# A change to a kernel

A Trainium2 kernel in Tile for eight cores. Each change is traced through the code before it is run; then its result is given, and at the end why.

## The inputs

From the reference program:

~~~python
D_MODEL = 1024
BATCH = 1
SEQ = 1024
DEPTH = 1
N_MIXERS = 2
EPS = 1e-6
GDN_QK_HEADS = 8
GDN_V_HEADS = 16
GDN_HEAD_DIM = 128
GDN_CONV = 4
GDN_CHUNK = 64
GDN_QK_W = GDN_QK_HEADS * GDN_HEAD_DIM
GDN_V_W = GDN_V_HEADS * GDN_HEAD_DIM
GDN_CONV_W = 2 * GDN_QK_W + GDN_V_W
GDN_IN = GDN_CONV_W + GDN_V_W + 2 * GDN_V_HEADS
NSA_HEADS = 16
NSA_GROUPS = 4
NSA_HPG = NSA_HEADS // NSA_GROUPS
NSA_HEAD_DIM = 64
NSA_CMP_LEN = 32
NSA_CMP_STRIDE = 16
NSA_SLC_LEN = 64
NSA_TOP_K = 8
NSA_WINDOW = 512
NSA_QBLOCK = 128
NSA_Q_W = NSA_HEADS * NSA_HEAD_DIM
NSA_KV_W = NSA_GROUPS * NSA_HEAD_DIM
NSA_IN = 2 * NSA_Q_W + 6 * NSA_KV_W + 3 * NSA_HEADS
REL_BUCKETS = 32
REL_MAX_DIST = 128
NEG_INF = -1e30
kernel_name = 'hybrid_gdn_nsa_adaln'
_drawn_inputs = setup_float32
def setup_float32(seed: int = 0) -> dict:
    key = jax.random.key(0)
    ks = jax.random.split(key, 20)
    n_a = (DEPTH + N_MIXERS - 1) // N_MIXERS
    n_b = DEPTH // N_MIXERS
    nrm = lambda k, shape, scale: jax.random.normal(k, shape, jnp.float32) * scale
    dt = jnp.exp(jax.random.uniform(ks[7], (n_a, GDN_V_HEADS), jnp.float32, math.log(1e-3), math.log(1e-1)))
    return {
        'x': nrm(ks[0], (BATCH, SEQ, D_MODEL), 1.0),
        'c': nrm(ks[1], (BATCH, D_MODEL), 1.0),
        'ada_w': nrm(ks[2], (DEPTH, D_MODEL, 3 * D_MODEL), D_MODEL ** -0.5),
        'ada_b': nrm(ks[3], (DEPTH, 3 * D_MODEL), 0.01),
        'norm_g': 1.0 + nrm(ks[4], (DEPTH, D_MODEL), 0.05),
        'gdn_w_in': nrm(ks[5], (n_a, D_MODEL, GDN_IN), D_MODEL ** -0.5),
        'gdn_conv_w': nrm(ks[6], (n_a, GDN_CONV, GDN_CONV_W), GDN_CONV ** -0.5),
        'gdn_a_log': jnp.log(jax.random.uniform(ks[8], (n_a, GDN_V_HEADS), jnp.float32, 1.0, 16.0)),
        'gdn_dt_bias': dt + jnp.log(-jnp.expm1(-dt)),
        'gdn_norm_w': 1.0 + nrm(ks[9], (n_a, GDN_HEAD_DIM), 0.05),
        'gdn_w_out': nrm(ks[10], (n_a, GDN_V_W, D_MODEL), GDN_V_W ** -0.5),
        'nsa_w_in': nrm(ks[11], (n_b, D_MODEL, NSA_IN), D_MODEL ** -0.5),
        'nsa_cmp_pos': nrm(ks[12], (n_b, 2, NSA_CMP_LEN, NSA_HEAD_DIM), 0.1),
        'nsa_cmp_w1': nrm(ks[13], (n_b, 2, NSA_CMP_LEN * NSA_HEAD_DIM, NSA_HEAD_DIM), (NSA_CMP_LEN * NSA_HEAD_DIM) ** -0.5),
        'nsa_cmp_w2': nrm(ks[14], (n_b, 2, NSA_HEAD_DIM, NSA_HEAD_DIM), NSA_HEAD_DIM ** -0.5),
        'nsa_w_out': nrm(ks[15], (n_b, NSA_Q_W, D_MODEL), NSA_Q_W ** -0.5),
        'rel_bias': nrm(ks[16], (REL_BUCKETS, NSA_HEADS), 0.5),
        'final_g': 1.0 + nrm(ks[17], (D_MODEL,), 0.05),
    }
def setup_float32(seed=0):
    import zlib
    import numpy as np
    out = dict(_drawn_inputs(seed))
    spreads = {}
    factors = {'ada_b': 5.087}
    for name, (base, spread) in spreads.items():
        noise = np.random.default_rng([zlib.crc32(name.encode()), seed]).standard_normal(out[name].shape)
        drawn = base * np.exp(spread * noise) if base else spread * noise
        out[name] = jnp.asarray(drawn.astype(out[name].dtype))
    for name, factor in factors.items():
        out[name] = (out[name] * factor).astype(out[name].dtype)
    return out
def setup_inputs():
    return {k: jnp.asarray(v).astype(jnp.bfloat16) for k, v in setup_float32(0).items()}
~~~

## The kernel

This version passes the check below.

~~~python
import concourse.bass as bass
import concourse.tile as tile
from concourse import mybir
from concourse.kernels.custom_comms.mesh import tile_mesh_allgather_device, tile_mesh_alltoall_device
BF = mybir.dt.bfloat16
F16 = mybir.dt.float16
F = mybir.dt.float32
ALU = mybir.AluOpType
AF = mybir.ActivationFunctionType
CORES = ("core_a", "core_b", "hbm")
GROUPS = [list(range(8))]
PIECES = [(0, 256), (256, 256), (512, 256), (768, 256)]
NQ = 4
EPS = 1e-6
def input_shard_spec():
    return {"ada_w": (None, None, CORES), "ada_b": (None, CORES)}
def kernel(tc, ins, outs):
    nc = tc.nc
    V, A, P, T = nc.vector, nc.scalar, nc.gpsimd, nc.tensor
    PE = []
    off = 0
    for s, n in PIECES:
        PE.append((s, n, n // 8, off))
        off += n // 8
    with (
        tc.sbuf_pool(name="const", bufs=1) as cp,
        tc.sbuf_pool(name="work", bufs=2) as wp,
        tc.psum_pool(name="ps", bufs=2) as pp,
        tc.psum_pool(name="ps1", bufs=1) as p1,
    ):
        def run(*gens):
            gens = [g_ if isinstance(g_, tuple) else (g_, 1) for g_ in gens]
            while gens:
                for item in list(gens):
                    for _ in range(item[1]):
                        if next(item[0], 0) == 0:
                            gens.remove(item)
                            break
        def chain(*gens):
            for g_ in gens:
                yield from g_
        def mmt(name="mm"):
            return pp.tile([128, 512], F, name=name, tag="mm")
        def gt(name="g"):
            return p1.tile([128, 512], F, name=name, tag="g")
        misc = p1.tile([128, 512], F, name="misc")
        def sct(w, n):
            if w == "B":
                return misc[:, 0:256]
            return p1.tile([128, n], F, name="sc" + w, tag="sc" + w)
        def ivx():
            return misc[:, 256:512]
        def tpt(name="tp"):
            return tpm
        tpm = p1.tile([128, 1024], BF, name="tpm")
        def ivt(q):
            return p1.tile([128, 512], F, name="iv", tag=f"iv{q % 2}")
        x = ins["x"][0]
        st = cp.tile([19, 128], BF, name="st")
        st2 = cp.tile([25, 128], BF, name="st2")
        ada = cp.tile([128, 8, 384], BF, name="ada")
        nc.scalar.dma_start(out=ada[:], in_=ins["ada_w"][0].rearrange("(k p) c -> p k c", p=128))
        pid = nc.sync.partition_id()
        nc.scalar.dma_start(out=st[0:8, :], in_=ins["c"][0].rearrange("(k p) -> k p", p=128))
        nc.scalar.dma_start(out=st[16:19, :], in_=ins["ada_b"][0].rearrange("(k p) -> k p", p=128))
        nc.scalar.dma_start(out=st[8:16, :], in_=ins["norm_g"][0].rearrange("(k p) -> k p", p=128))
        xs = cp.tile([128, 1024], BF, name="xs")
        for (s, n, tk, o) in PE:
            nc.sync.dma_start(out=xs[o:o + tk, :], in_=x[bass.ds(pid * tk + s, tk), :])
        W = cp.tile([128, 8, 772], BF, name="W")
        win = ins["gdn_w_in"][0].rearrange("(k p) c -> p k c", p=128)
        cw = ins["gdn_conv_w"][0]
        nc.sync.dma_start(out=W[:, :, 128:256], in_=win[:, :, bass.ds(pid * 128 + 1024, 128)])
        nc.sync.dma_start(out=W[:, :, 0:128], in_=win[:, :, bass.ds(pid * 128, 128)])
        nc.sync.dma_start(out=st2[12:16, :], in_=cw[:, bass.ds(pid * 128 + 1024, 128)])
        nc.sync.dma_start(out=st2[8:12, :], in_=cw[:, bass.ds(pid * 128, 128)])
        nc.sync.dma_start(out=W[:, :, 256:512], in_=win[:, :, bass.ds(pid * 256 + 2048, 256)])
        nc.sync.dma_start(out=st2[16:20, :], in_=cw[:, bass.ds(pid * 256 + 2048, 128)])
        nc.sync.dma_start(out=st2[20:24, :], in_=cw[:, bass.ds(pid * 256 + 2176, 128)])
        nc.sync.dma_start(out=st2[24:25, :], in_=ins["gdn_norm_w"][:, :])
        nc.sync.dma_start(out=st2[0:8, :], in_=ins["final_g"][:].rearrange("(k p) -> k p", p=128))
        with nc.allow_non_contiguous_dma(reason="four columns"):
            nc.sync.dma_start(out=W[:, :, 768:770], in_=win[:, :, bass.ds(pid * 2 + 6144, 2)])
            nc.sync.dma_start(out=W[:, :, 770:772], in_=win[:, :, bass.ds(pid * 2 + 6160, 2)])
        al = cp.tile([128, 4], BF, name="al")
        nc.sync.dma_start(out=al[:, 0:2], in_=ins["gdn_a_log"][0:1, bass.ds(pid * 2, 2)].broadcast_to([128, 2]))
        nc.sync.dma_start(out=al[:, 2:4], in_=ins["gdn_dt_bias"][0:1, bass.ds(pid * 2, 2)].broadcast_to([128, 2]))
        nc.sync.dma_start(out=W[:, :, 512:768], in_=win[:, :, bass.ds(pid * 256 + 4096, 256)])
        WO = cp.tile([128, 16, 1024], BF, name="WO")
        wov = ins["gdn_w_out"][0].rearrange("(k p) c -> p k c", p=128)
        ident = cp.tile([128, 128], BF, name="ident")
        ones = cp.tile([128, 128], BF, name="ones")
        nones = cp.tile([128, 128], BF, name="nones")
        tri = cp.tile([128, 128], BF, name="tri")
        onesf = cp.tile([128, 128], F, name="onesf")
        trif = cp.tile([128, 128], F, name="trif")
        mQ = cp.tile([128, 4, 128], BF, name="mQ")
        mA = cp.tile([128, 4, 128], BF, name="mA")
        nhalf = cp.tile([128, 16], F, name="nhalf")
        V.memset(ones[:], 1.0)
        V.memset(nones[:], -1.0)
        V.memset(onesf[:], 1.0)
        V.memset(nhalf[:], -0.5)
        P.affine_select(out=ident[:], in_=ones[:], pattern=[[-1, 128]], base=0, channel_multiplier=1,
                        compare_op=ALU.is_equal, fill=0.0)
        P.affine_select(out=tri[:], in_=ones[:], pattern=[[1, 128]], base=0, channel_multiplier=-1,
                        compare_op=ALU.is_ge, fill=0.0)
        P.affine_select(out=trif[:], in_=onesf[:], pattern=[[1, 128]], base=0, channel_multiplier=-1,
                        compare_op=ALU.is_ge, fill=0.0)
        V.memset(mQ[:], 0.0)
        V.memset(mA[:], 0.0)
        P.affine_select(out=mQ[:], in_=mQ[:], pattern=[[0, 4], [1, 128]], base=0, channel_multiplier=-1,
                        compare_op=ALU.is_ge, fill=-1e30)
        P.affine_select(out=mA[:], in_=mA[:], pattern=[[0, 4], [-1, 128]], base=0, channel_multiplier=1,
                        compare_op=ALU.is_gt, fill=-1e30)
        id64 = cp.tile([128, 4, 64], F16, name="id64")
        masks = cp.tile([128, 3, 64], F16, name="masks")
        bms = []
        for w in (16, 32, 64):
            bm = wp.tile([128, 128 // w, w], BF, name=f"bm{w}", bufs=1)
            P.affine_select(out=bm[:], in_=ones[:].rearrange("p (a b) -> p a b", b=w), pattern=[[-w, 128 // w], [0, w]],
                            base=0, channel_multiplier=1, compare_op=ALU.is_ge, fill=0.0)
            P.affine_select(out=bm[:], in_=bm[:], pattern=[[w, 128 // w], [0, w]], base=w - 1,
                            channel_multiplier=-1, compare_op=ALU.is_ge, fill=0.0)
            bms.append(bm[:].rearrange("p a b -> p (a b)"))
        bs = wp.tile([128, 128], BF, name="bs", bufs=1)
        P.affine_select(out=bs[:], in_=bms[0], pattern=[[-1, 128]], base=0, channel_multiplier=1,
                        compare_op=ALU.is_gt, fill=0.0)
        V.tensor_tensor(out=id64[:, 0, :], in0=ident[:, 0:64], in1=ident[:, 64:128], op=ALU.add)
        V.tensor_copy(id64[:, 1:4, :], id64[:, 0:1, :].broadcast_to([128, 3, 64]))
        for i in range(3):
            V.tensor_tensor(out=masks[:, i, :], in0=bms[i][:, 0:64], in1=bms[i][:, 64:128], op=ALU.add)
        for i in (2, 1):
            V.tensor_tensor(out=masks[:, i, :], in0=masks[:, i, :], in1=masks[:, i - 1, :], op=ALU.subtract)
        V.tensor_tensor(out=masks[:, 0, :], in0=bs[:, 0:64], in1=bs[:, 64:128], op=ALU.add)
        sel = cp.tile([128, 4], F, name="sel")
        V.tensor_tensor(out=sel[:], in0=ident[:, 28:32], in1=ident[:, 60:64], op=ALU.add)
        for j in (2, 3):
            V.tensor_tensor(out=sel[:], in0=sel[:], in1=ident[:, 32 * j + 28:32 * j + 32], op=ALU.add)
        tp = tpt()
        T.transpose(tp[:, 0:19], st[:], ident[0:19, 0:19])
        cs = cp.tile([128, 19], F, name="cs")
        V.tensor_copy(cs[:], tp[:, 0:19])
        ct = cp.tile([128, 8], F, name="ct")
        A.activation(ct[:], cs[:, 0:8], AF.Tanh, scale=0.5)
        cond = cp.tile([128, 8], BF, name="cond")
        V.scalar_tensor_tensor(out=cond[:], in0=ct[:], scalar=1.0, in1=cs[:, 0:8], op0=ALU.add, op1=ALU.mult)
        pm = mmt("pm")
        for j in range(3):
            for k in range(8):
                T.matmul(pm[:, j:j + 1], ada[:, k, j * 128:(j + 1) * 128], cond[:, k:k + 1],
                         start=(k == 0), stop=(k == 7))
        modl = cp.tile([128, 3], F, name="modl")
        V.scalar_tensor_tensor(out=modl[:], in0=pm[:, 0:3], scalar=0.5, in1=cs[:, 16:19], op0=ALU.mult, op1=ALU.add)
        mod8 = cp.tile([128, 8, 3], F, name="mod8")
        tile_mesh_allgather_device(tc, mod8[:], modl[:], "R p f -> S p R f", replica_groups=GROUPS)
        sqj = wp.tile([128, 1024], BF, name="sqj", bufs=1)
        xss = cp.tile([128, 1], F, name="xss")
        A.activation(sqj[:], xs[:], AF.Square, accum_out=xss[:])
        xms = cp.tile([128, 1], F, name="xms")
        V.tensor_scalar(out=xms[:], in0=xss[:], scalar1=1.0 / 1024, scalar2=EPS, op0=ALU.mult, op1=ALU.add)
        xr = cp.tile([128, 1], F, name="xr")
        P.tensor_tensor(out=xr[:], in0=xms[:], in1=nhalf[:, 0:1], op=ALU.pow)
        xn = wp.tile([128, 1024], BF, name="xn", bufs=1)
        V.tensor_scalar(out=xn[:], in0=xs[:], scalar1=xr[:], scalar2=None, op0=ALU.mult)
        modf = mod8[:].rearrange("p r j -> p (r j)")
        gs = cp.tile([128, 8], F, name="gs")
        V.scalar_tensor_tensor(out=gs[:], in0=modf[:, 8:16], scalar=1.0, in1=cs[:, 8:16], op0=ALU.add, op1=ALU.mult)
        xl = [cp.tile([128, 8, 32], BF, name=f"xl{q}") for q in range(NQ)]
        tp = tpt()
        for k in range(8):
            T.transpose(tp[:, k * 128:(k + 1) * 128], xn[:, k * 128:(k + 1) * 128], ident[:])
        pwm = mmt("pwm")
        for i in range(12):
            T.matmul(pwm[:], xn[:, 0:128], xn[:, 0:512], start=True, stop=True)
        tpq = tp[:].rearrange("p (k q t) -> p q k t", k=8, q=4)
        for q in range(NQ):
            xm = wp.tile([128, 8, 32], F, name="xm")
            V.tensor_tensor(out=xm[:], in0=tpq[:, q], in1=gs[:].unsqueeze(2).broadcast_to([128, 8, 32]), op=ALU.mult)
            V.tensor_tensor(out=xl[q][:], in0=xm[:], in1=modf[:, 0:8].unsqueeze(2).broadcast_to([128, 8, 32]), op=ALU.add)
        evall = cp.tile([128, NQ, 2048], BF, name="evall")
        ev = [evall[:, q, :].rearrange("p (r k t) -> p r k t", r=8, k=8) for q in range(NQ)]
        with tc.collective(replica_groups=GROUPS, shared_outs=[evall[:, q, :] for q in range(NQ)], sems=NQ) as cc:
            for q in range(NQ):
                cc.remote_dma_broadcast_einops(evall[:, q, :].rearrange("p (r f) -> p r f", r=8),
                                               xl[q][:].rearrange("p k t -> p (k t)"),
                                               remote_sem=cc.sems[q], repeat="R p f -> S p R f")
            for q in range(NQ):
                cc.wait_inc(cc.sems[q], 16, acquire=[evall[:, q, :]])
        for g in range(4):
            V.tensor_copy(WO[0:1, g * 4, 0:1], ev[NQ - 1][0:1, 0, 0, 0:1])
            nc.sync.dma_start(out=WO[:, g * 4:g * 4 + 4, :], in_=wov[:, g * 4:g * 4 + 4, :])
        tp = tpt()
        T.transpose(tp[:, 0:25], st2[:], ident[0:25, 0:25])
        cs2 = cp.tile([128, 25], F, name="cs2")
        V.tensor_copy(cs2[:], tp[:, 0:25])
        cd = cp.tile([128, 16, 128], BF, name="cd")
        for i in range(16):
            V.tensor_scalar(out=cd[:, i, :], in0=ident[:], scalar1=cs2[:, 8 + i:9 + i], scalar2=None, op0=ALU.mult)
        nw = cp.tile([128, 1], F, name="nw")
        V.tensor_scalar(out=nw[:], in0=cs2[:, 24:25], scalar1=0.5, scalar2=None, op0=ALU.mult)
        xT = cp.tile([128, 8, 128], BF, name="xT")
        tp = tpt()
        for k in range(8):
            T.transpose(tp[:, k * 128:(k + 1) * 128], xs[:, k * 128:(k + 1) * 128], ident[:])
        A.copy(xT[:].rearrange("p k i -> p (k i)"), tp[:])
        halo = [None]
        qkv = cp.tile([128, 4, 1024], BF, name="qkv")
        zs = cp.tile([128, 2, 1024], BF, name="zs")
        Ub, T64b = [], []
        for i in range(NQ):
            u = cp.tile([128, 4, 128], F16, name=f"U{i}")
            P.memset(u[:], 0.0)
            Ub.append(u)
            u = cp.tile([64, 4, 64], F16, name=f"T64{i}")
            P.memset(u[:], 0.0)
            T64b.append(u)
        S = []
        for h in range(2):
            s0 = wp.tile([128, 128], BF, name=f"S{h}", tag=f"S{h}", bufs=3)
            V.memset(s0[:], 0.0)
            S.append(s0)
        def proj(q):
            t0 = q * 256
            pre = wp.tile([128, 4, 259], BF, name="pre")
            if q == 0:
                V.memset(pre[:, :, 0:3], 0.0)
            else:
                V.tensor_copy(pre[:, :, 0:3], halo[0][:, :, 256:259])
            halo[0] = pre
            def mm_w(ps, t):
                for k in range(8):
                    T.matmul(ps[:, t % 2 * 256:(t % 2 + 1) * 256], W[:, k, t * 128:(t + 1) * 128], ev[q][:, :, k, :],
                             start=(k == 0), stop=(k == 7))
            def conv(pc, t):
                for w in range(4):
                    T.matmul(pc[:, t % 2 * 256:(t % 2 + 1) * 256], cd[:, t * 4 + w, :], pre[:, t, w:w + 256],
                             start=(w == 0), stop=(w == 3))
            def tanh(ps):
                th = wp.tile([128, 512], BF, name="th")
                A.activation(th[:], ps[:], AF.Tanh, scale=0.5)
                return th
            def gate2(th, ps, dst):
                V.scalar_tensor_tensor(out=dst, in0=th[:].rearrange("p (t n) -> p t n", t=2), scalar=1.0,
                                       in1=ps[:].rearrange("p (t n) -> p t n", t=2), op0=ALU.add, op1=ALU.mult)
            for tp2 in range(2):
                ps = mmt("pj")
                mm_w(ps, tp2 * 2)
                yield 1
                mm_w(ps, tp2 * 2 + 1)
                A.copy(pre[:, tp2 * 2:tp2 * 2 + 2, 3:259], ps[:].rearrange("p (t n) -> p t n", t=2))
                yield 1
            pc0 = mmt("pc")
            conv(pc0, 0)
            conv(pc0, 1)
            th0 = tanh(pc0)
            yield 1
            pc1 = mmt("pc")
            conv(pc1, 2)
            conv(pc1, 3)
            gate2(th0, pc0, qkv[:, 0:2, t0:t0 + 256])
            th1 = tanh(pc1)
            yield 1
            gate2(th1, pc1, qkv[:, 2:4, t0:t0 + 256])
            pz = mmt("pz")
            mm_w(pz, 4)
            yield 1
            mm_w(pz, 5)
            thz = tanh(pz)
            yield 1
            gate2(thz, pz, zs[:, :, t0:t0 + 256])
            yield 1
        def sm(name, dt=F):
            return cp.tile([128, 8, 2], dt, name=name)
        def bc2(ap):
            return ap.unsqueeze(1).broadcast_to([128, 8, 2])
        beta, xa, ax, ex, lx, g = sm("beta"), sm("xa"), sm("ax"), sm("ex"), sm("lx"), sm("g")
        eg, ed, egt = sm("eg"), sm("ed"), sm("egt")
        ba = cp.tile([128, 8, 4], F, name="ba")
        ea = cp.tile([128, 2], F, name="ea")
        dtb = cp.tile([128, 2], F, name="dtb")
        gc = cp.tile([128, 16], F, name="gc")
        fl = lambda t: t[:].rearrange("p n h -> p (n h)")
        TGs = [cp.tile([128, 4, 128], F16, name=f"TG{q}") for q in range(NQ)]
        A.activation(ea[:], al[:, 0:2], AF.Exp)
        V.tensor_copy(dtb[:], al[:, 2:4])
        def gates():
            bts = []
            for h in range(2):
                pb = ivt(h)
                for q in (2 * h, 2 * h + 1):
                    for k in range(8):
                        j = k % 4
                        T.matmul(pb[32 * j:32 * j + 32, (q % 2) * 256:(q % 2) * 256 + 256], W[:, k, 740:772],
                                 ev[q][:, :, k, :], start=(k < 4), stop=(k >= 4))
                bt = wp.tile([128, 512], F, name="bt", tag="bt", bufs=2)
                (A.copy if h == 0 else V.tensor_copy)(bt[:], pb[:])
                bts.append(bt)
            yield 1
            pba = gt("pba")
            for h in range(2):
                for n in range(4):
                    T.matmul(pba[:, (h * 4 + n) * 4:(h * 4 + n) * 4 + 4], bts[h][:, n * 128:n * 128 + 128], sel[:],
                             start=True, stop=True)
            V.tensor_copy(ba[:].rearrange("p n c -> p (n c)"), pba[:, 0:32])
            V.tensor_tensor(out=xa[:], in0=ba[:, :, 2:4], in1=bc2(dtb[:]), op=ALU.add)
            V.scalar_tensor_tensor(out=ax[:], in0=xa[:], scalar=-1.0, in1=xa[:], op0=ALU.mult, op1=ALU.min)
            A.activation(beta[:], ba[:, :, 0:2], AF.Tanh, scale=0.5)
            A.activation(ex[:], ax[:], AF.Exp)
            A.activation(lx[:], ex[:], AF.Ln, bias=1.0)
            yield 1
            V.tensor_scalar(out=beta[:], in0=beta[:], scalar1=0.5, scalar2=0.5, op0=ALU.mult, op1=ALU.add)
            V.scalar_tensor_tensor(out=lx[:], in0=xa[:], scalar=0.0, in1=lx[:], op0=ALU.max, op1=ALU.add)
            V.scalar_tensor_tensor(out=g[:], in0=lx[:], scalar=-1.0, in1=bc2(ea[:]), op0=ALU.mult, op1=ALU.mult)
            for q in range(NQ):
                P.tensor_tensor(out=TGs[q][:], in0=tri[:].unsqueeze(1).broadcast_to([128, 4, 128]),
                                in1=g[:, q * 2:q * 2 + 2, :].rearrange("p n h -> p (n h)").unsqueeze(2).broadcast_to([128, 4, 128]),
                                op=ALU.mult)
            yield 1
            gfl = g[:].rearrange("p n h -> p (n h)")
            pg = gt("pg")
            T.matmul(pg[:, 0:16], trif[:], gfl, start=True, stop=True)
            T.matmul(pg[:, 16:32], onesf[:], gfl, start=True, stop=True)
            V.tensor_copy(gc[:], pg[:, 0:16])
            A.activation(fl(eg), pg[:, 0:16], AF.Exp)
            V.tensor_tensor(out=fl(ed), in0=pg[:, 16:32], in1=gc[:], op=ALU.subtract)
            A.activation(fl(egt), pg[:, 16:32], AF.Exp)
            A.activation(fl(ed), fl(ed), AF.Exp)
            yield 1
        R = [{} for _ in range(NQ)]
        def decays(q):
            r = R[q]
            TG = TGs[q]
            TGf = TG[:].rearrange("p u c -> p (u c)")
            if q >= 2:
                dec = ada[:].rearrange("p k c -> p (k c)")[:, (q - 2) * 1536:(q - 1) * 1536]
            else:
                dec = cp.tile([128, 1536], BF, name=f"dec{q}")[:]
            egb, DQ, DA = dec[:, 0:512], dec[:, 512:1024], dec[:, 1024:1536]
            pe = gt("pe")
            T.matmul(pe[:], ones[:], TGf, start=True, stop=True)
            A.activation(egb, pe[:], AF.Exp)
            yield 1
            pq = gt("pq")
            T.matmul(pq[:], ones[:], TGf, start=True, stop=False)
            for u in range(4):
                T.matmul(pq[:, u * 128:(u + 1) * 128], TG[:, u, :], nones[:], start=False, stop=False)
            T.matmul(pq[:], ident[:], mQ[:].rearrange("p u c -> p (u c)"), start=False, stop=True)
            A.activation(DQ, pq[:], AF.Exp)
            yield 1
            tp = tpm[:, 0:512]
            for u in range(4):
                T.transpose(tp[:, u * 128:(u + 1) * 128], DQ[:, u * 128:(u + 1) * 128], ident[:])
            A.copy(DA, tp)
            r["egb"], r["DQ"], r["DA"] = egb, DQ, DA
            yield 1
        def pre(q):
            t0 = q * 256
            r = R[q]
            us = slice(q * 2, q * 2 + 2)
            ct_ = lambda name: cp.tile([128, 4, 128], BF, name=f"{name}{q}")
            sq = wp.tile([128, 2, 256], BF, name="sq")
            V.tensor_tensor(out=sq[:], in0=qkv[:, 0:2, t0:t0 + 256], in1=qkv[:, 0:2, t0:t0 + 256], op=ALU.mult)
            yield 1
            pss = ivx()
            for t in (1, 0):
                for n in range(2):
                    T.matmul(pss[:, t * 2 + n:t * 2 + n + 1], sq[:, t, n * 128:(n + 1) * 128], ones[:, 0:1],
                             start=True, stop=True)
            tp = tpm[:, 0:768]
            for n in range(2):
                for t in range(3):
                    T.transpose(tp[:, (n * 3 + t) * 128:(n * 3 + t + 1) * 128],
                                qkv[:, 1 + t, t0 + n * 128:t0 + (n + 1) * 128], ident[:])
            ss = wp.tile([128, 4], F, name="ss")
            V.tensor_scalar(out=ss[:], in0=pss[:, 0:4], scalar1=4 * EPS, scalar2=None, op0=ALU.add)
            rk2 = wp.tile([128, 2], F, name="rk2")
            V.reciprocal(rk2[:], ss[:, 2:4])
            rk = wp.tile([128, 2], F, name="rk")
            P.tensor_tensor(out=rk[:], in0=ss[:, 2:4], in1=nhalf[:, 0:2], op=ALU.pow)
            def bh(ap):
                return ap.unsqueeze(2).broadcast_to([128, 2, 2])
            KV = wp.tile([128, 2, 3, 128], BF, name="KV")
            A.copy(KV[:].rearrange("p n t c -> p (n t c)"), tp)
            aa = cp.tile([128, 2, 2], F, name=f"aa{q}")
            V.tensor_tensor(out=aa[:], in0=beta[:, us, :], in1=bh(rk2[:]), op=ALU.mult)
            c1 = cp.tile([128, 2], F, name=f"c1{q}")
            V.tensor_scalar(out=c1[:], in0=ss[:, 0:2], scalar1=EPS * 128, scalar2=None, op0=ALU.mult)
            sV = wp.tile([128, 2, 2], F, name="sV")
            sW = wp.tile([128, 2, 2], F, name="sW")
            V.scalar_tensor_tensor(out=sW[:], in0=aa[:], scalar=-1.0, in1=eg[:, us, :], op0=ALU.mult, op1=ALU.mult)
            V.scalar_tensor_tensor(out=sV[:], in0=beta[:, us, :], scalar=0.5, in1=bh(rk[:]), op0=ALU.mult, op1=ALU.mult)
            yield 1
            Vb, Kd, QdT = ct_("Vb"), ct_("Kd"), ct_("QdT")
            Kw = wp.tile([128, 4, 128], BF, name="Kw", bufs=3)
            r.update(Kw=Kw, aa=aa, QdT=QdT, Vb=Vb, Kd=Kd, c1=c1)
            for n in range(2):
                for h in range(2):
                    u = n * 2 + h
                    V.tensor_scalar(out=Kw[:, u, :], in0=KV[:, n, 0, :], scalar1=sW[:, n, h:h + 1], scalar2=None, op0=ALU.mult)
                    V.tensor_scalar(out=Kd[:, u, :], in0=KV[:, n, 0, :], scalar1=ed[:, q * 2 + n, h:h + 1], scalar2=None,
                                    op0=ALU.mult)
                    A.activation(Vb[:, u, :], KV[:, n, 1 + h, :], AF.Copy, scale=sV[:, n, h:h + 1])
                yield 1
        def inv(q):
            t0 = q * 256
            r = R[q]
            DQ, DA, egb, aa, Kw = r["DQ"], r["DA"], r["egb"], r["aa"], r["Kw"]
            ct_ = lambda name: cp.tile([128, 4, 128], BF, name=f"{name}{q}")
            W64 = lambda name, n=1: wp.tile([128, n, 4, 64], F16, name=name, tag=f"{name}{q % 2}", bufs=1)
            HB = ((slice(0, 64), slice(0, 64)), (slice(64, 128), slice(64, 128)))
            mk = lambda i: masks[:, i, :].unsqueeze(1).broadcast_to([128, 4, 64])
            v4 = lambda ap: ap.rearrange("p (w u c) -> p w u c", u=4, c=64)
            fc = lambda ap: ap.rearrange("p u c -> p (u c)")
            def mm64(out, lhsT, rhs):
                for u in range(4):
                    for rb, _ in HB:
                        T.matmul(out[rb, u, :], lhsT[rb, u, :], rhs[rb, u, :], start=True, stop=True)
            pG = ivt(q)
            for n in range(2):
                cs_ = slice(t0 + n * 128, t0 + (n + 1) * 128)
                T.matmul(pG[:, n * 256:(n + 1) * 256], qkv[:, 1, cs_], qkv[:, 0:2, cs_], start=True, stop=True)
            pGv = pG[:].rearrange("p (n t c) -> p n t c", n=2, t=2)
            Am = wp.tile([128, 4, 128], F16, name="Am")
            for u in range(4):
                V.scalar_tensor_tensor(out=Am[:, u, :], in0=pGv[:, u // 2, 1, :], scalar=aa[:, u // 2, u % 2:u % 2 + 1],
                                       in1=DA[:, u * 128:u * 128 + 128], op0=ALU.mult, op1=ALU.mult)
            yield 1
            AF_ = W64("AF")
            for rb, cb in HB:
                V.tensor_copy(AF_[rb, 0], Am[rb, :, cb])
            QKD = ct_("QKD")
            for n in range(2):
                V.tensor_tensor(out=QKD[:, n * 2:n * 2 + 2, :],
                                in0=pGv[:, n, 0, :].unsqueeze(1).broadcast_to([128, 2, 128]),
                                in1=DQ[:, n * 256:n * 256 + 256].rearrange("p (h c) -> p h c", h=2), op=ALU.mult)
            r["QKD"] = QKD
            B = W64("B0", 3)
            V.tensor_tensor(out=B[:, 0], in0=AF_[:, 0], in1=mk(0), op=ALU.mult)
            yield 1
            V.transpose(fc(B[:, 2]), fc(B[:, 0]))
            V.tensor_tensor(out=B[:, 1], in0=id64[:], in1=B[:, 0], op=ALU.subtract)
            U, T64 = Ub[q], T64b[q]
            yield 1
            p = v4(ivt(q)[:])
            mm64(p[:, 0], B[:, 2], B[:, 0])
            mm64(p[:, 1], B[:, 0], B[:, 2])
            B1 = W64("B1", 3)
            A.copy(B1[:, 0], p[:, 0])
            V.tensor_copy(B1[:, 2], p[:, 1])
            yield 1
            p = v4(ivt(q)[:])
            px = v4(ivx())
            mm64(p[:, 0], B1[:, 2], B1[:, 0])
            mm64(p[:, 1], B1[:, 0], B1[:, 2])
            mm64(px[:, 0], B1[:, 2], B[:, 1])
            B2 = W64("B2", 3)
            A.copy(B2[:, 0:3:2], p)
            V.tensor_tensor(out=B2[:, 1], in0=px[:, 0], in1=B[:, 1], op=ALU.add)
            Lo = W64("Lo", 2)
            V.tensor_tensor(out=Lo[:, 0], in0=AF_[:, 0], in1=mk(1), op=ALU.mult)
            yield 1
            p = v4(ivt(q)[:])
            mm64(p[:, 1], B2[:, 0], B2[:, 2])
            mm64(p[:, 0], B2[:, 2], B2[:, 1])
            B3 = W64("B3", 3)
            A.copy(B3[:, 2], p[:, 1])
            V.tensor_tensor(out=B3[:, 1], in0=p[:, 0], in1=B2[:, 1], op=ALU.add)
            V.tensor_tensor(out=Lo[:, 1], in0=AF_[:, 0], in1=mk(2), op=ALU.mult)
            yield 1
            p = v4(ivt(q)[:])
            mm64(p[:, 0], B3[:, 2], B3[:, 1])
            SU = W64("SU0", 2)
            V.tensor_tensor(out=SU[:, 0], in0=p[:, 0], in1=B3[:, 1], op=ALU.add)
            yield 1
            V.transpose(fc(SU[:, 1]), fc(SU[:, 0]))
            QdT = r["QdT"]
            V.tensor_tensor(out=QdT[:, 0:2, :],
                            in0=qkv[:, 0, t0:t0 + 128].unsqueeze(1).broadcast_to([128, 2, 128]),
                            in1=egb[:, 0:256].rearrange("p (h c) -> p h c", h=2), op=ALU.mult)
            yield 1
            for i in (0, 1):
                p = v4(ivt(q)[:])
                mm64(p[:, 0], Lo[:, i], SU[:, 1])
                Z = W64("Z")
                V.tensor_tensor(out=Z[:, 0], in0=id64[:], in1=p[:, 0], op=ALU.subtract)
                yield 1
                p = v4(ivt(q)[:])
                if i == 0:
                    mm64(p[:, 0], Z[:, 0], SU[:, 0])
                    mm64(p[:, 1], SU[:, 0], Z[:, 0])
                    SU1 = W64("SU1", 2)
                    A.copy(SU1[:, 0], p[:, 0])
                    V.tensor_copy(SU1[:, 1], p[:, 1])
                    SU = SU1
                else:
                    mm64(p[:, 1], SU[:, 0], Z[:, 0])
                    for u in range(4):
                        T.matmul(p[0:64, 0, u, :], Z[0:64, 0, u, :], SU[0:64, 0, u, :], start=True, stop=True)
                    V.tensor_copy(U[64:128, :, 64:128], p[64:128, 1])
                    A.copy(T64[:], p[0:64, 0])
                    A.copy(U[0:64, :, 0:64], p[0:64, 1])
                yield 1
            p2 = ivt(q)
            p2v = p2[0:64, 0:256].rearrange("p (u c) -> p u c", u=4)
            for u in range(4):
                T.matmul(p2v[:, u, :], Am[64:128, u, 0:64], U[64:128, u, 64:128], start=True, stop=True)
            X2 = wp.tile([64, 4, 64], F16, name="X2")
            A.copy(X2[:], p2v)
            V.tensor_tensor(out=QdT[:, 2:4, :],
                            in0=qkv[:, 0, t0 + 128:t0 + 256].unsqueeze(1).broadcast_to([128, 2, 128]),
                            in1=egb[:, 256:512].rearrange("p (h c) -> p h c", h=2), op=ALU.mult)
            yield 1
            p3 = ivt(q)
            p3v = p3[0:64, 0:256].rearrange("p (u c) -> p u c", u=4)
            for u in range(4):
                T.matmul(p3v[:, u, :], T64[:, u, :], X2[:, u, :], start=True, stop=True)
            V.tensor_scalar(out=U[0:64, :, 64:128], in0=p3v, scalar1=-1.0, scalar2=None, op0=ALU.mult)
            r["U"] = U
            yield 1
            pw = ivt(q)
            for u in range(4):
                T.matmul(pw[:, u * 128:(u + 1) * 128], Kw[:, u, :], U[:, u, :], start=True, stop=True)
            wT = ct_("wT")
            A.copy(wT[:].rearrange("p u c -> p (u c)"), pw[:])
            r["wT"] = wT
            yield 1
        lag = []
        def drain():
            for g_ in list(lag):
                if next(g_, 0) == 0:
                    lag.remove(g_)
        def outgate(q, n, pov):
            r, og, ch = R[q], ogs[q], q * 2 + n
            oss = wp.tile([128, 2], F, name="oss")
            jk = wp.tile([128, 128], BF, name="jk")
            for h in range(2):
                A.activation(jk[:], pov[:, h, :], AF.Square, accum_out=oss[:, h:h + 1])
            orr = wp.tile([128, 2], F, name="orr")
            V.tensor_scalar(out=orr[:], in0=oss[:], scalar1=1.0 / 128, scalar2=r["c1"][:, n:n + 1], op0=ALU.mult,
                            op1=ALU.add)
            P.tensor_tensor(out=orr[:], in0=orr[:], in1=nhalf[:, 0:2], op=ALU.pow)
            yield 1
            ogt = wp.tile([128, 2, 128], BF, name="ogt")
            for h in range(2):
                A.activation(ogt[:, h, :], pov[:, h, :], AF.Copy, scale=orr[:, h:h + 1])
            yield 1
            tp = tpm[:, 768:1024]
            for h in range(2):
                T.transpose(tp[:, h * 128:(h + 1) * 128], ogt[:, h, :], ident[:])
            for h in range(2):
                V.scalar_tensor_tensor(out=og[:, n * 4:n * 4 + 4, h, :],
                                       in0=tp[:, h * 128:(h + 1) * 128].rearrange("p (d t) -> p d t", d=4), scalar=nw[:],
                                       in1=zs[:, h, ch * 128:ch * 128 + 128].rearrange("p (d t) -> p d t", d=4),
                                       op0=ALU.mult, op1=ALU.mult)
            yield 1
        def scan(q):
            r = R[q]
            for n in range(2):
                ch = q * 2 + n
                pvs = sct("A", 512)
                pv, psn = pvs[:, 0:256], pvs[:, 256:512]
                for h in range(2):
                    u = n * 2 + h
                    T.matmul(pv[:, h * 128:(h + 1) * 128], r["U"][:, u, :], r["Vb"][:, u, :], start=True, stop=False)
                    T.matmul(pv[:, h * 128:(h + 1) * 128], r["wT"][:, u, :], S[h][:], start=False, stop=True)
                vn = wp.tile([128, 2, 128], BF, name="vn")
                A.copy(vn[:].rearrange("p h c -> p (h c)"), pv)
                drain()
                yield 1
                if ch < 7:
                    for h in range(2):
                        T.matmul(psn[:, h * 128:(h + 1) * 128], r["Kd"][:, n * 2 + h, :], vn[:, h, :],
                                 start=True, stop=True)
                po = sct("B", 256) if n == 0 else gt("po")[:, 0:256]
                pov = po.rearrange("p (h c) -> p h c", h=2)
                So = list(S)
                if ch < 7:
                    for h in range(2):
                        sn = wp.tile([128, 128], BF, name=f"S{h}", tag=f"S{h}", bufs=3)
                        V.scalar_tensor_tensor(out=sn[:], in0=S[h][:], scalar=egt[:, ch, h:h + 1],
                                               in1=psn[:, h * 128:(h + 1) * 128], op0=ALU.mult, op1=ALU.add)
                        S[h] = sn
                for h in range(2):
                    u = n * 2 + h
                    T.matmul(pov[:, h, :], r["QdT"][:, u, :], So[h][:], start=True, stop=False)
                    T.matmul(pov[:, h, :], r["QKD"][:, u, :], vn[:, h, :], start=False, stop=True)
                drain()
                lag.append(outgate(q, n, pov))
                yield 1
        def finish():
            while lag:
                drain()
                yield 1
        oas = {}
        ya = evall[:].rearrange("p q f -> p (q f)").rearrange("p (r f) -> p r f", r=8)
        yo = cp.tile([128, 1024], BF, name="yo")
        def exchange(pi):
            og = ogs[pi]
            s, ln, tk, o = PE[pi]
            oa = cp.tile([128, 8, 2, tk], BF, name=f"oa{pi}")
            tile_mesh_alltoall_device(tc, oa[:].rearrange("p r h t -> p r (h t)"), og[:].rearrange("p r h t -> p r (h t)"),
                                      replica_groups=GROUPS)
            oas[pi] = oa
        def out_piece(pi):
            s, ln, tk, o = PE[pi]
            oa = oas[pi]
            py = mmt("py")
            pyv = py[:, 0:8 * tk].rearrange("p (m t) -> p m t", m=8)
            for m in range(8):
                for k in range(16):
                    T.matmul(pyv[:, m, :], WO[:, k, m * 128:(m + 1) * 128], oa[:, k // 2, k % 2, :],
                             start=(k == 0), stop=(k == 15))
                if m % 2:
                    yield 1
            x1 = wp.tile([128, 8, tk], F, name="x1")
            V.tensor_tensor(out=x1[:], in0=pyv, in1=modf[:, 16:24].unsqueeze(2).broadcast_to([128, 8, tk]), op=ALU.mult)
            V.tensor_tensor(out=x1[:], in0=x1[:], in1=xT[:, :, o:o + tk], op=ALU.add)
            sq = wp.tile([128, 8, tk], BF, name="sqx")
            A.activation(sq[:], x1[:], AF.Square)
            yield 1
            ps = mmt("pso")
            pr = slice(32 * pi, 32 * pi + 32)
            for m in range(8):
                T.matmul(ps[pr, 0:1], sq[:, m, :], ones[:, 0:1], start=(m == 0), stop=(m == 7))
            rr = wp.tile([128, 1], F, name="rr")
            V.tensor_scalar(out=rr[pr], in0=ps[pr, 0:1], scalar1=1.0 / 1024, scalar2=EPS, op0=ALU.mult, op1=ALU.add)
            P.tensor_tensor(out=rr[pr], in0=rr[pr], in1=nhalf[pr, 0:1], op=ALU.pow)
            xo = wp.tile([128, 8, tk], BF, name="xo")
            V.tensor_tensor(out=xo[:], in0=x1[:], in1=cs2[:, 0:8].unsqueeze(2).broadcast_to([128, 8, tk]), op=ALU.mult)
            yield 1
            tp = tpt()
            for m in range(8):
                T.transpose(tp[pr, m * 128:(m + 1) * 128], xo[:, m, :], ident[:])
            A.activation(yo[pr, 0:512], tp[pr, 0:512], AF.Copy, scale=rr[pr])
            V.tensor_scalar(out=yo[pr, 512:1024], in0=tp[pr, 512:1024], scalar1=rr[pr], scalar2=None, op0=ALU.mult)
            yield 1
        def gather(p0, p1):
            pr = slice(32 * p0, 32 * p1)
            tile_mesh_allgather_device(tc, ya[pr], yo[pr], "R p f -> S p R f", replica_groups=GROUPS)
            for pi in range(p0, p1):
                s, ln, tk, o = PE[pi]
                nc.sync.dma_start(out=outs[0][0, s:s + ln, :].rearrange("(r t) c -> t r c", r=8),
                                  in_=ya[32 * pi:32 * pi + 32])
        ogs = [cp.tile([128, 8, 2, tk], BF, name=f"og{i}") for i, (s, ln, tk, o) in enumerate(PE)]
        def xch(pi):
            exchange(pi)
            yield 1
        with tc.manual_schedule(engines={mybir.EngineType.PE, mybir.EngineType.Activation, mybir.EngineType.DVE}):
            run(proj(0))
            run(gates(), proj(1))
            run(chain(decays(0), decays(1)), chain(pre(0), pre(1)))
            run(inv(0), inv(1), (chain(decays(2), proj(2), pre(2), decays(3), proj(3), pre(3)), 2))
            run(chain(scan(0), scan(1)), inv(2), inv(3))
            run(finish())
            exchange(0)
            exchange(1)
            run(chain(scan(2), scan(3)), chain(out_piece(0), out_piece(1)))
            run(finish())
            exchange(2)
            exchange(3)
            run(out_piece(2))
            gather(0, 3)
            run(out_piece(3))
            gather(3, 4)
~~~

## The check

Each version is built for the chip and then run in the instruction-level simulator with its race detector on. The run must end, and the outputs must be finite and agree with the reference within bounds. A version can fail by a data race, a semaphore race, a deadlock, NaN or inf, wrong values, a read of memory that it has not written, or a refusal by the build. The simulator fills memory that was never written with NaN and refuses most reads of bytes that still belong to an earlier tile. Tile gives a tile its slot at its first write; tiles of one tag take their slots in the order in which the code first writes them, while other ready work may be reordered; a deadlock over slots is found when the kernel is built.

## Change 1, to the kernel above

~~~diff
--- before.py
+++ after.py
@@ -36,6 +36,14 @@
                         if next(item[0], 0) == 0:
                             gens.remove(item)
                             break
+        def mix(*gens):
+            gens = list(gens)
+            while gens:
+                for g_ in list(gens):
+                    if next(g_, 0) == 0:
+                        gens.remove(g_)
+                    else:
+                        yield 1
         def chain(*gens):
             for g_ in gens:
                 yield from g_
@@ -133,7 +141,7 @@
         for i in (2, 1):
             V.tensor_tensor(out=masks[:, i, :], in0=masks[:, i, :], in1=masks[:, i - 1, :], op=ALU.subtract)
         V.tensor_tensor(out=masks[:, 0, :], in0=bs[:, 0:64], in1=bs[:, 64:128], op=ALU.add)
-        sel = cp.tile([128, 4], F, name="sel")
+        sel = cp.tile([128, 4], F16, name="sel")
         V.tensor_tensor(out=sel[:], in0=ident[:, 28:32], in1=ident[:, 60:64], op=ALU.add)
         for j in (2, 3):
             V.tensor_tensor(out=sel[:], in0=sel[:], in1=ident[:, 32 * j + 28:32 * j + 32], op=ALU.add)
@@ -216,10 +224,9 @@
             P.memset(u[:], 0.0)
             T64b.append(u)
         S = []
-        for h in range(2):
-            s0 = wp.tile([128, 128], BF, name=f"S{h}", tag=f"S{h}", bufs=3)
-            V.memset(s0[:], 0.0)
-            S.append(s0)
+        s0 = wp.tile([128, 2, 128], BF, name="sn", bufs=3)
+        V.memset(s0[:], 0.0)
+        S += [s0[:, 0, :], s0[:, 1, :]]
         def proj(q):
             t0 = q * 256
             pre = wp.tile([128, 4, 259], BF, name="pre")
@@ -282,6 +289,7 @@
         gc = cp.tile([128, 16], F, name="gc")
         fl = lambda t: t[:].rearrange("p n h -> p (n h)")
         TGs = [cp.tile([128, 4, 128], F16, name=f"TG{q}") for q in range(NQ)]
+        dg = cp.tile([128, 14, 128], F16, name="dg")
         A.activation(ea[:], al[:, 0:2], AF.Exp)
         V.tensor_copy(dtb[:], al[:, 2:4])
         def gates():
@@ -293,7 +301,7 @@
                         j = k % 4
                         T.matmul(pb[32 * j:32 * j + 32, (q % 2) * 256:(q % 2) * 256 + 256], W[:, k, 740:772],
                                  ev[q][:, :, k, :], start=(k < 4), stop=(k >= 4))
-                bt = wp.tile([128, 512], F, name="bt", tag="bt", bufs=2)
+                bt = wp.tile([128, 512], F16, name="bt", tag="bt", bufs=2)
                 (A.copy if h == 0 else V.tensor_copy)(bt[:], pb[:])
                 bts.append(bt)
             yield 1
@@ -327,6 +335,10 @@
             A.activation(fl(egt), pg[:, 16:32], AF.Exp)
             A.activation(fl(ed), fl(ed), AF.Exp)
             yield 1
+            for ch in range(7):
+                for h in range(2):
+                    P.tensor_scalar(out=dg[:, ch * 2 + h, :], in0=ident[:], scalar1=egt[:, ch, h:h + 1], scalar2=None,
+                                    op0=ALU.mult)
         R = [{} for _ in range(NQ)]
         def decays(q):
             r = R[q]
@@ -359,8 +371,8 @@
             r = R[q]
             us = slice(q * 2, q * 2 + 2)
             ct_ = lambda name: cp.tile([128, 4, 128], BF, name=f"{name}{q}")
-            sq = wp.tile([128, 2, 256], BF, name="sq")
-            V.tensor_tensor(out=sq[:], in0=qkv[:, 0:2, t0:t0 + 256], in1=qkv[:, 0:2, t0:t0 + 256], op=ALU.mult)
+            sq = wp.tile([128, 2, 256], BF, name="sq", bufs=2)
+            A.activation(sq[:], qkv[:, 0:2, t0:t0 + 256], AF.Square)
             yield 1
             pss = ivx()
             for t in (1, 0):
@@ -392,13 +404,13 @@
             V.scalar_tensor_tensor(out=sV[:], in0=beta[:, us, :], scalar=0.5, in1=bh(rk[:]), op0=ALU.mult, op1=ALU.mult)
             yield 1
             Vb, Kd, QdT = ct_("Vb"), ct_("Kd"), ct_("QdT")
-            Kw = wp.tile([128, 4, 128], BF, name="Kw", bufs=3)
+            Kw = wp.tile([128, 4, 128], BF, name="Kw", bufs=4)
             r.update(Kw=Kw, aa=aa, QdT=QdT, Vb=Vb, Kd=Kd, c1=c1)
             for n in range(2):
                 for h in range(2):
                     u = n * 2 + h
                     V.tensor_scalar(out=Kw[:, u, :], in0=KV[:, n, 0, :], scalar1=sW[:, n, h:h + 1], scalar2=None, op0=ALU.mult)
-                    V.tensor_scalar(out=Kd[:, u, :], in0=KV[:, n, 0, :], scalar1=ed[:, q * 2 + n, h:h + 1], scalar2=None,
+                    P.tensor_scalar(out=Kd[:, u, :], in0=KV[:, n, 0, :], scalar1=ed[:, q * 2 + n, h:h + 1], scalar2=None,
                                     op0=ALU.mult)
                     A.activation(Vb[:, u, :], KV[:, n, 1 + h, :], AF.Copy, scale=sV[:, n, h:h + 1])
                 yield 1
@@ -528,8 +540,10 @@
         lag = []
         def drain():
             for g_ in list(lag):
-                if next(g_, 0) == 0:
+                if next(g_[0], 0) == 0:
                     lag.remove(g_)
+                    if g_[2] == 1:
+                        exchange(g_[1])
         def outgate(q, n, pov):
             r, og, ch = R[q], ogs[q], q * 2 + n
             oss = wp.tile([128, 2], F, name="oss")
@@ -553,7 +567,6 @@
                                        in0=tp[:, h * 128:(h + 1) * 128].rearrange("p (d t) -> p d t", d=4), scalar=nw[:],
                                        in1=zs[:, h, ch * 128:ch * 128 + 128].rearrange("p (d t) -> p d t", d=4),
                                        op0=ALU.mult, op1=ALU.mult)
-            yield 1
         def scan(q):
             r = R[q]
             for n in range(2):
@@ -563,30 +576,28 @@
                 for h in range(2):
                     u = n * 2 + h
                     T.matmul(pv[:, h * 128:(h + 1) * 128], r["U"][:, u, :], r["Vb"][:, u, :], start=True, stop=False)
-                    T.matmul(pv[:, h * 128:(h + 1) * 128], r["wT"][:, u, :], S[h][:], start=False, stop=True)
+                    T.matmul(pv[:, h * 128:(h + 1) * 128], r["wT"][:, u, :], S[h], start=False, stop=True)
                 vn = wp.tile([128, 2, 128], BF, name="vn")
                 A.copy(vn[:].rearrange("p h c -> p (h c)"), pv)
                 drain()
                 yield 1
-                if ch < 7:
-                    for h in range(2):
-                        T.matmul(psn[:, h * 128:(h + 1) * 128], r["Kd"][:, n * 2 + h, :], vn[:, h, :],
-                                 start=True, stop=True)
-                po = sct("B", 256) if n == 0 else gt("po")[:, 0:256]
-                pov = po.rearrange("p (h c) -> p h c", h=2)
                 So = list(S)
                 if ch < 7:
                     for h in range(2):
-                        sn = wp.tile([128, 128], BF, name=f"S{h}", tag=f"S{h}", bufs=3)
-                        V.scalar_tensor_tensor(out=sn[:], in0=S[h][:], scalar=egt[:, ch, h:h + 1],
-                                               in1=psn[:, h * 128:(h + 1) * 128], op0=ALU.mult, op1=ALU.add)
-                        S[h] = sn
+                        T.matmul(psn[:, h * 128:(h + 1) * 128], dg[:, ch * 2 + h, :], So[h], start=True, stop=False)
+                        T.matmul(psn[:, h * 128:(h + 1) * 128], r["Kd"][:, n * 2 + h, :], vn[:, h, :],
+                                 start=False, stop=True)
+                    sn = wp.tile([128, 2, 128], BF, name="sn", bufs=3)
+                    A.copy(sn[:].rearrange("p h c -> p (h c)"), psn)
+                    S[:] = [sn[:, 0, :], sn[:, 1, :]]
+                po = sct("B", 256) if n == 0 else gt("po")[:, 0:256]
+                pov = po.rearrange("p (h c) -> p h c", h=2)
                 for h in range(2):
                     u = n * 2 + h
-                    T.matmul(pov[:, h, :], r["QdT"][:, u, :], So[h][:], start=True, stop=False)
+                    T.matmul(pov[:, h, :], r["QdT"][:, u, :], So[h], start=True, stop=False)
                     T.matmul(pov[:, h, :], r["QKD"][:, u, :], vn[:, h, :], start=False, stop=True)
                 drain()
-                lag.append(outgate(q, n, pov))
+                lag.append((outgate(q, n, pov), q, n))
                 yield 1
         def finish():
             while lag:
@@ -643,22 +654,14 @@
                 nc.sync.dma_start(out=outs[0][0, s:s + ln, :].rearrange("(r t) c -> t r c", r=8),
                                   in_=ya[32 * pi:32 * pi + 32])
         ogs = [cp.tile([128, 8, 2, tk], BF, name=f"og{i}") for i, (s, ln, tk, o) in enumerate(PE)]
-        def xch(pi):
-            exchange(pi)
-            yield 1
         with tc.manual_schedule(engines={mybir.EngineType.PE, mybir.EngineType.Activation, mybir.EngineType.DVE}):
             run(proj(0))
             run(gates(), proj(1))
-            run(chain(decays(0), decays(1)), chain(pre(0), pre(1)))
-            run(inv(0), inv(1), (chain(decays(2), proj(2), pre(2), decays(3), proj(3), pre(3)), 2))
+            run(chain(mix(decays(0), pre(0)), inv(0)), chain(mix(decays(1), pre(1)), inv(1)),
+                (chain(mix(proj(2), decays(2)), mix(proj(3), pre(2), decays(3)), pre(3)), 2))
             run(chain(scan(0), scan(1)), inv(2), inv(3))
-            run(finish())
-            exchange(0)
-            exchange(1)
             run(chain(scan(2), scan(3)), chain(out_piece(0), out_piece(1)))
             run(finish())
-            exchange(2)
-            exchange(3)
             run(out_piece(2))
             gather(0, 3)
             run(out_piece(3))
~~~

### Trace

1. The hunks in order.
 - `mix`: a round-robin generator; no buffers.
 - `sel` and `bt` go from F to F16.
 - `S0`/`S1` tags become one tag `sn`, [128,2,128], 3 slots, with `S` holding APs.
 - `dg`, a new `cp` tile [128,14,128] F16, is filled by Pool at the end of `gates`.
 - `sq` is made by ACT Square; `Kw` gets 4 slots; `Kd` moves to Pool.
 - `drain` takes tuples and calls `exchange`; `outgate` loses its last yield.
 - `scan` forms the decayed state in PSUM by a `dg` matmul and evacuates it with one ACT copy.
 - The run list is regrouped; explicit `exchange` calls and one `finish` go.

2. `sel` and `bt`. `sel` holds only 0 and 1, exact in F16. `bts[h]` is written by `A.copy`/`V.tensor_copy` from `pb` (a PSUM read to SBUF, legal) and used as lhsT against `sel`, both F16. The values are partial logits of order one, so the rounding is about 2^-11. The junk rows of `W[:, k, 740:772]` are finite projections multiplied by zeros. No harm.

3. Does `s0` share slots with the later `sn` tiles? Both carry `name="sn"`. The passing code's `ct_` lambda shows that the name determines the tag, since otherwise its one-slot tiles would collide. Order: s0 slot 0, ch 0 slot 1, ch 1 slot 2, ch 2 slot 0. The ch 2 write needs the reads of s0, all in ch 0 (`wT`, `dg`, `QdT`), and these are earlier in PE order. The last write is ch 6 and it is read in ch 7. `S[:] = [...]` mutates the closed-over list, and `So = list(S)` keeps the old APs. No slot cycle.

4. `dg`. The loop follows the last `yield 1` of `gates`; is it run? `run` keeps calling `next` until it returns 0, so the trailing code executes in run 2. Indices reach ch*2+h = 13 of 14, and ch 7 is skipped in `scan` by `if ch < 7`. `egt[:, ch, h:h+1]` is a [128,1] F32 scalar written by ACT in the previous segment. Pool reads and writes SBUF only. The decay is written before any read.

5. The state matmul. `dg` as lhsT is a diagonal, so its transpose is itself and the product is egt[p]*S[p,:]; since `egt` comes from `onesf`, it is the same on all partitions. Kd.T @ vn is added with `start=False`. The F16 by BF pair is already used in `r["U"]` against `r["Vb"]`. Groups in the bank: pv h0, pv h1, then psn h0 start+add and psn h1 start+add, each closed before the next start. The Trainium skill's PSUM page says the first flag clears bits over the whole bank but not data, so finished pv and psn h0 survive.

6. Does the `dg` matmul race the `vn` copy? It needs no `vn`, so PE could write psn while ACT reads pv in the same bank, which the PSUM page lists as a collision. Both are slices of one tile `pvs`, and the copy is traced first. Tile serialises same-bank accesses of two engines within a tensor, so the matmul waits. The `sn` copy likewise follows both Kd matmuls.

7. Kd on Pool: `KV` is SBUF and `ed` a per-partition scalar. KV has two slots. Does KV(2) reach its slot too early? In run 4 the first two streams do decays and pre alternately: rounds 1 to 7 are d1,p1,d2,p2,d3,p3,p4. KV(0) and KV(1) are written in round 4 and last read in round 7. Stream 3 steps twice: proj has 9 yields and decays 3, so 12 steps fill 6 rounds. Step 13 is proj(3), step 14 pre(2) segment 1 (round 7), step 17 pre(2) segment 2 (round 9). sq(0) and sq(1) are read in round 4, before sq(2) in round 7; sV, sW, ss and KV are all past their last readers by round 9. Pool's reads hang only on earlier work. pre(3) follows the end of pre(2). `Kw` has four slots for four tiles, needed because inv(0) reads Kw late.

8. PSUM under the new mix. `decays` takes tag `g`, writes and reads it within one segment, three times; interleaved streams never hold it across a yield. `tpm` in decays and pre is transposed and copied within one segment, so one tile's tracked dependences order it. `misc` through `ivx()` is likewise consumed in its segment. Tag `mm` is used by one proj at a time, as pre and decays use none. iv0 and iv1 belong to inv(0) and inv(1). proj(2) completes before pre(2) starts, proj(3) before pre(3), and inv(0) and inv(1) each follow their own pre through `chain`.

9. Lag cadence. `outgate` has two yields and ends on the third `next`. (q,0) appended after drain 2 gets segment 1 and 2 in chunk n=1, so `misc` is free before the next n=0. (q,1) reads its `g` tile in the next scan's n=0 drains, before the next `gt("po")`; no other `g` user runs then. Does `exchange(q)` come with half of `og` written? (q,0) ends two drains earlier than (q,1), so both halves are in when g_[2]==1 fires.

10. Is `oas[pi]` set before `out_piece(pi)`? exchange(0) fires in scan(1), chunk n=1, inside run 5. In run 6, scan(2) does (1,1) segments 1, 2 and 3 in rounds 1 to 3, so exchange(1) is issued in round 3. out_piece(0) has 7 yields, so out_piece(1) begins in round 8. exchange(2) comes at round 7, exchange(3) in `finish`, all before `out_piece(2)` and `out_piece(3)`. `ogs` is built before any run. Every core issues the exchanges in the same order 0,1,2,3; the interior of `tile_mesh_alltoall_device` is not printed, and the calls keep their own buffers.

11. Space: `dg` +3584 bytes, Kw +1024, `bt` -2048, S 1536 against 1536. Growth is about 2.5 KiB over roughly 200,000 bytes of about 212,992, a margin of more than 5 KiB.

12. Numerics: `egt` rounds to F16 once per chunk, and the state still ends in BF as before; vanishing decays only lose tiny terms. Square on ACT gives the same BF squares.

13. Weighing: no step led to a failure. The riskiest new access is the `dg` matmul writing psn beside the ACT read of pv, closed by the same-tile bank dependence on `pvs`. Residual doubt lies in the earlier interleaving of the exchanges. The forecast is a pass.

Verdict before the run: it passes the check (chance of passing: 84 in 100).

### Result

The version passed the check.

## Why change 1 passed

A near version deadlocked:

~~~text
concourse.bass_interp.DeadlockException: Deadlock detected!
Tile Kw_1241 (needed by I-1242, InstTensorScalarPtr from kernel.py::412) is waiting for a slot of tag 'Kw' (without tag= or offset=, a tile's tag is its name) of pool 'work' (bufs=3); all of that tag's slots are held by Kw_802, Kw_812, Kw_949.
If the tiles on a line above must be live at the same time, raise bufs= for their tag or give some of them another tag.
Core 0, ins I-1245, InstTensorScalarPtr from kernel.py::412 deadlocked waiting for instruction I-1242, InstTensorScalarPtr from kernel.py::412 to start in instruction I-1245
[cut]
~~~

From that version to this one:

~~~diff
--- before.py
+++ after.py
@@ -372,5 +372,5 @@
             us = slice(q * 2, q * 2 + 2)
             ct_ = lambda name: cp.tile([128, 4, 128], BF, name=f"{name}{q}")
-            sq = wp.tile([128, 2, 256], BF, name="sq")
+            sq = wp.tile([128, 2, 256], BF, name="sq", bufs=2)
             A.activation(sq[:], qkv[:, 0:2, t0:t0 + 256], AF.Square)
             yield 1
@@ -405,5 +405,5 @@
             yield 1
             Vb, Kd, QdT = ct_("Vb"), ct_("Kd"), ct_("QdT")
-            Kw = wp.tile([128, 4, 128], BF, name="Kw", bufs=3)
+            Kw = wp.tile([128, 4, 128], BF, name="Kw", bufs=4)
             r.update(Kw=Kw, aa=aa, QdT=QdT, Vb=Vb, Kd=Kd, c1=c1)
             for n in range(2):
~~~

The change breaks most easily at the `Kw` slots. `Kw` is written in `pre(q)` but read only in the last segment of `inv(q)`, by `T.matmul(pw[:, u * 128:(u + 1) * 128], Kw[:, u, :], U[:, u, :], start=True, stop=True)`.

The new run list puts `inv(0)` and `inv(1)` beside a third stream stepped twice per round, which reaches `pre(2)` and then `pre(3)`. By the `yield` counts, `pre(3)` first writes its `Kw` in round 16, when `inv(0)`, which starts in round 8, is at the ninth of its fifteen segments; its read of `Kw` comes in round 22. All four tiles are then alive at once, and the list of `manual_schedule` engines fixes the order in which DVE issues those writes.

`bufs=4` gives each tile its own slot. The near version had `bufs=3`, and its message says so: a fourth `Kw` tile is "waiting for a slot of tag 'Kw'", all three held. By the same counts, the `V.tensor_scalar` that writes it sits in DVE order before the `inv` work that would lead to the read freeing a slot. The deciding rule, from the message, is that tiles of one tag which must be live together need that many `bufs`.

The other differing line, `sq` with `bufs=2`, changes nothing: pool `work` already has `bufs=2`.

The trace in hindsight. The forecast was right. Step 7 decided it: "`Kw` has four slots for four tiles, needed because inv(0) reads Kw late." That is the cause the near run shows, though the step did not work out the round of the fourth write. Two details of the trace are false, and neither bears on the result. Step 8 says that `decays` takes tag `g` three times, but it does so twice (`pe` and `pq`), and its third segment uses `tpm`. Steps 7 and 10 number the runs one too high: in the new list the run with `inv(0)` is the third, and the two runs with `scan` are the fourth and fifth. The pass settles the residual doubt of step 13 about the order of the exchanges, as far as the simulator goes; how they behave on a chip is not run. Step 10 rested on the unprinted interior of `tile_mesh_alltoall_device`. Step 13 named the `dg` matmul beside the ACT read of `pv` as riskiest; the near run points to the slots instead.

To carry over. When a regrouped run list lets a later `pre` run ahead of an earlier `inv` under a fixed engine order, count how many tiles of each tag are written before the first one's last read, and compare that with `bufs`.
